# A change to a kernel

A Trainium2 kernel in raw Bass for eight cores. Each change is traced through the code before it is run; then its result is given, and at the end why.

## The inputs

From the reference program:

~~~python
D_MODEL = 1024
BATCH = 8
SEQ = 2048
DEPTH = 2
DEC_BATCH = 128
DEC_SEQ = 1
CHUNK = 128
D_A = D_MODEL
GMLP_HEADS = 4
GMLP_HEAD_DIM = D_A // GMLP_HEADS
D_B = D_MODEL
SSM_GROUP = 16
SSM_GROUPS = D_B // SSM_GROUP
SSM_STATE = 64
D_FF = 4 * D_MODEL
N_IN = 2 * D_A + D_B + 2 * D_MODEL
EPS = 1e-6
def setup_inputs(seed: int = 0) -> dict:
    key = jax.random.key(seed)
    ks = jax.random.split(key, 32)
    f32 = jnp.float32
    nrm = lambda k, shape, s: jax.random.normal(k, shape, f32) * s
    lam_im = jnp.tile(math.pi * jnp.arange(SSM_STATE, dtype=f32)[None, None, :], (DEPTH, SSM_GROUPS, 1))
    return {
        "x_prompt": nrm(ks[0], (BATCH, SEQ, D_MODEL), 1.0),
        "x_sample": nrm(ks[1], (DEC_BATCH, DEC_SEQ, D_MODEL), 1.0),
        "c_prompt": nrm(ks[2], (BATCH, D_MODEL), 1.0),
        "c_sample": nrm(ks[3], (DEC_BATCH, D_MODEL), 1.0),
        "state_ssm_re": nrm(ks[4], (DEPTH, DEC_BATCH, SSM_GROUPS, SSM_STATE), 0.5),
        "state_ssm_im": nrm(ks[5], (DEPTH, DEC_BATCH, SSM_GROUPS, SSM_STATE), 0.5),
        "w_ada": nrm(ks[6], (DEPTH, D_MODEL, 6 * D_MODEL), 0.5 * D_MODEL ** -0.5),
        "b_ada": nrm(ks[7], (DEPTH, 6 * D_MODEL), 0.01),
        "g_norm1": 1.0 + nrm(ks[8], (DEPTH, D_MODEL), 0.05),
        "g_norm2": 1.0 + nrm(ks[9], (DEPTH, D_MODEL), 0.05),
        "w_in": nrm(ks[10], (DEPTH, D_MODEL, N_IN), D_MODEL ** -0.5),
        "g_v": 1.0 + nrm(ks[11], (DEPTH, D_A), 0.05),
        "w_spatial": nrm(ks[12], (DEPTH, GMLP_HEADS, CHUNK, CHUNK), CHUNK ** -0.5),
        "b_spatial": 1.0 + nrm(ks[13], (DEPTH, GMLP_HEADS, CHUNK), 0.1),
        "lam_re": -0.5 * jnp.exp(nrm(ks[14], (DEPTH, SSM_GROUPS, SSM_STATE), 0.05)),
        "lam_im": lam_im,
        "log_dt": jax.random.uniform(ks[15], (DEPTH, SSM_GROUPS), f32, math.log(1e-3), math.log(1e-1)),
        "b_re": nrm(ks[16], (DEPTH, SSM_GROUPS, SSM_STATE, SSM_GROUP), (2 * SSM_GROUP) ** -0.5),
        "b_im": nrm(ks[17], (DEPTH, SSM_GROUPS, SSM_STATE, SSM_GROUP), (2 * SSM_GROUP) ** -0.5),
        "c_re": nrm(ks[18], (DEPTH, SSM_GROUPS, SSM_GROUP, SSM_STATE), (2 * SSM_STATE) ** -0.5),
        "c_im": nrm(ks[19], (DEPTH, SSM_GROUPS, SSM_GROUP, SSM_STATE), (2 * SSM_STATE) ** -0.5),
        "d_skip": nrm(ks[20], (DEPTH, D_B), 1.0),
        "w_glu": nrm(ks[21], (DEPTH, D_B, D_B), D_B ** -0.5),
        "b_glu": nrm(ks[22], (DEPTH, D_B), 0.01),
        "w_out": nrm(ks[23], (DEPTH, D_MODEL, D_MODEL), D_MODEL ** -0.5),
        "w_ff1": nrm(ks[24], (DEPTH, D_MODEL, D_FF), D_MODEL ** -0.5),
        "w_ff2": nrm(ks[25], (DEPTH, D_FF, D_MODEL), D_FF ** -0.5),
        "g_final": 1.0 + nrm(ks[26], (D_MODEL,), 0.05),
    }
~~~

## The kernel

This version passes the check below. Parts that the changes do not touch are left out, as marked.

~~~python
import numpy as np
import contextlib
import concourse.bass as bass
import concourse.mybir as mybir
from concourse.bass_utils import run_bass_kernel_spmd
F32 = mybir.dt.float32
BF16 = mybir.dt.bfloat16
I32 = mybir.dt.int32
AF = mybir.ActivationFunctionType
ALU = mybir.AluOpType
D = 1024
NT = 2064
TT = [(0, 416), (416, 416), (832, 416), (1248, 416), (1664, 400)]
TU = [(0, 512), (512, 512), (1024, 512), (1536, 512), (2048, 16)]
UP = [0, 1, 2, 3, 4]
DOWN = [4, 3, 2, 1, 0]
DEPTH = 2
# ... lines 18 to 22 left out
        self.sem = sem
        self.n = 0
        self.seen = seen
        self.now = {}
    def one(self, key=None):
        self.n += 1
        self.now[key] = self.n
        return 1
    def dma(self, key=None):
        self.n += 16
        self.now[key] = self.n
        return 16
    def at(self, key):
        return self.seen[key] if self.seen else 1
# ... lines 37 to 40 left out
    def wait_ge(self, sig, value):
        if value > self.met.get(sig, 0):
            self.h.wait_ge(sig.sem, value)
            self.met[sig] = value
# ... lines 45 to 50 left out
    def take(self, e, sig, key):
        b = self.n % 8
        self.n += 1
        if self.user[b] is not None:
            old, k = self.user[b]
            e.wait_ge(old, old.at(k))
        self.user[b] = (sig, key)
        self.holding[key] = self.tiles[b]
        return self.tiles[b]
def advance(steps, n):
    for _ in range(n):
        next(steps, None)
# ... lines 63 to 88 left out
def build_once(seen):
# ... lines 90 to 113 left out
    Bre_d = din("Bre", [DEPTH, 128, 512])
    Bim_d = din("Bim", [DEPTH, 128, 512])
    Cre_d = din("Cre", [DEPTH, 128, 512])
    Cim_d = din("Cim", [DEPTH, 128, 512])
# ... lines 118 to 127 left out
    tc_d = dscratch("tctab", [DEPTH, 8, 128, 2560], BF16)
# ... lines 129 to 131 left out
    x32 = sb("x32", [128, 8 * NT], F32)
    hb = sb("hb", [128, 8 * NT], BF16)
    bA = sb("bA", [128, 8 * NT], BF16)
    bB = sb("bB", [128, 8 * NT], BF16)
    wts = sb("wts", [128, NWS, 8, 512], BF16)
    arena = sb("arena", [128, 2048], F32)
    aux = sb("aux", [128, 2080], F32)
    tb = sb("tb", [128, 4, 512], BF16)
# ... lines 140 to 143 left out
    epsb = sb("epsb", [128, 1], F32)
# ... lines 145 to 156 left out
    pst = [st.enter_context(nc.psum_tensor("ps%d" % i, [128, 512], F32)) for i in range(8)]
    nrm = [aux[:, 416 * i:416 * i + 416] for i in range(2)]
# ... lines 159 to 165 left out
    Hst = x32[:, 8256:16448].bitcast(BF16).rearrange("p (g r a i w) -> p g r a i w", g=32, r=2, a=4, i=32)
# ... lines 167 to 173 left out
    h0b = hb[:, 0:1024].rearrange("p (g r t) -> p g r t", g=32, r=2)
    vs_bf = arena[0:16, 1536:2048].bitcast(BF16)
    E = [arena[:, 256 * i:256 * i + 256] for i in range(8)]
    Ec = [arena[:, 0:1024].rearrange("p (k i n) -> p i k n", k=4, i=4)[:, i, :, :] for i in range(4)]
# ... lines 178 to 187 stand in the diff
        sigs[name] = Sig(st.enter_context(nc.semaphore(name)), seen.setdefault(name, {}))
        return sigs[name]
    mm_done = sig("mm_done")
    act_done = sig("act_done")
    dve_done = sig("dve_done")
# ... lines 193 to 201 left out
    sin_ld = sig("sin_ld")
    cin_ld = sig("cin_ld")
    tab_st = [sig("tab_st%d" % i) for i in range(4)]
# ... lines 205 to 214 left out
    banks = Banks(pst)
    pst_of = banks.holding
# ... lines 217 to 219 left out
        t0, tn = TT[ti]
# ... lines 221 to 229 left out
    AR, AI, CR, CI, A8R, A8I, ABR, ABI = (s5c[:, i, :] for i in range(8))
    LAST = {"S": 4, "V": 16, "U": 4, "GA": 4, "GB": 4, "GLU": 4, "OUT": 0, "fu0": 0}
    def half_units(name):
        return [(m, ti) for half in range(2) for ti in UP for m in range(4 * half, 4 * half + 4)]
    def wsrc(key):
# ... lines 235 to 238 left out
        if name in ("U", "V", "S", "GA", "GB"):
            base = {"U": 0, "V": 1024, "S": 2048, "GA": 3072, "GB": 4096}[name]
# ... lines 241 to 259 left out
    def _(h):
# ... lines 261 to 273 left out
        def ada(l, b):
# ... lines 275 to 277 left out
            bank = banks.take(e, dve_done, ("mod", l, b))
# ... lines 279 to 282 left out
            ins.then_inc(mm_done.sem, mm_done.one(("mod", l, b)))
        def stat(N, ti):
            t0, tn = TT[ti]
            bank = banks.take(e, act_done, ("rms", N, ti))
# ... lines 287 to 291 left out
            ins.then_inc(mm_done.sem, mm_done.one(("st", N, ti)))
# ... lines 293 to 295 left out
                e.wait_ge(dve_done, dve_done.at(("hs", N)))
        def s_tile(l, slots, ti, m0=0, m1=8):
# ... lines 298 to 304 stand in the diff
            hb_ready(("n2", l), ti)
            for m in range(8):
                bank = banks.take(e, act_done, ("fu0", l, m, ti))
                project(bank, slots[m // 4], m % 4, hb, t0, tn, ("fu0", l, m, ti))
        def out_tile(l, slots, ti):
            t0, tn = TT[ti]
            e.wait_ge(dve_done, dve_done.at(("GLU", l, 7, ti)))
            for m in range(8):
                bank = banks.take(e, dve_done, ("OUT", l, m, ti))
                project(bank, slots[m // 4], m % 4, bB, t0, tn, ("OUT", l, m, ti))
        def fd3_tile(l, slots, ti):
            t0, tn = TT[ti]
            e.wait_ge(dve_done, dve_done.at(("fu3", l, 7, ti)))
            for m in range(8):
                bank = banks.take(e, dve_done, ("fd3", l, m, ti))
# ... lines 320 to 358 left out
        def states(l):
            if l:
                e.wait_ge(gw_ld, gw_ld.at(l))
# ... lines 362 to 368 stand in the diff
                bq = [banks.take(e, act_done if q % 2 == 0 else dve_done, ("Q", l, k, q)) for q in range(4)]
                for j in range(8):
                    for ri in range(2):
                        for q in range(4):
# ... lines 373 to 376 left out
                            if j == 7 and ri == 1:
                                ins.then_inc(mm_done.sem, mm_done.one(("Q", l, k, q)))
            bq = [banks.take(e, dve_done, ("ssm", l, q)) for q in range(4)]
            for k in range(8):
                for ri in range(2):
                    for q in range(4):
# ... lines 383 to 385 left out
                        if k == 7 and ri == 1:
                            ins.then_inc(mm_done.sem, mm_done.one(("ssm", l, q)))
        def v_half(l, cb):
            s = weights(("V", l, cb))
            for i in range(17):
                rows = 128 if i < 16 else 16
                bank = banks.take(e, act_done, ("V", l, cb, i))
# ... lines 393 to 396 left out
        def mix(l, m, ti):
            t0, tn = TU[ti]
            hh = m // 2
            bank = banks.take(e, dve_done, ("mix", l, m, ti))
# ... lines 401 to 409 left out
            ins.then_inc(mm_done.sem, mm_done.one(("mix", l, m, ti)))
        def u_half(l, half):
            s = weights(("U", l, half))
            units = [(m, ti) for ti in UP for m in range(4 * half, 4 * half + 4)]
            for n in range(len(units) + 2):
                if n < len(units):
                    m, ti = units[n]
                    t0, tn = TU[ti]
                    bank = banks.take(e, act_done, ("U", l, m, ti))
# ... lines 419 to 421 left out
        def gate_half(l, name, half):
            s = weights((name, l, half))
            for ti in UP:
                t0, tn = TT[ti]
                for m in range(4 * half, 4 * half + 4):
                    bank = banks.take(e, act_done, (name, l, m, ti))
# ... lines 428 to 432 left out
        def kernel_of(l, k):
            s = weights(("tc", l, k))
            W, Bb = tc_view(s)
            bank = banks.take(e, act_done, ("zs", l, k - 1)) if k else banks.take(e, dve_done, ("ktd", l, 0))
# ... lines 437 to 441 left out
            ins.then_inc(mm_done.sem, mm_done.one(("kt", l, k)))
            kt_bank[l, k] = bank
            return s
        def s5_out(l, s0):
            s = s0
            for k in range(8):
# ... lines 448 to 457 left out
                for b in range(4):
                    for tau in range(2 * b + 2):
                        lo = max(tau, 2 * b)
# ... lines 461 to 467 stand in the diff
                            for q in range(4):
                                p = slice(32 * q, 32 * q + 32)
                                ins = h.matmul(yb[b][p, 256 * i2:256 * i2 + 256], lhsT=W[:, 2 * b + i2 + 1, q, ri, :],
                                               rhs=Hst[:, 4 * k + q, ri, :, :, :].rearrange("p a i w -> p a w i"),
                                               start=False, stop=False, skip_group_check=True, tile_position=(0, 32 * q))
                    ins.then_inc(mm_done.sem, mm_done.one(("y", l, k, b)))
# ... lines 474 to 484 left out
                ins.then_inc(mm_done.sem, mm_done.one(("y", l, k, 4)))
                s = s_next
        def glu_half(l, half):
            s = weights(("GLU", l, half))
            for ti in UP:
                t0, tn = TT[ti]
                for m in range(4 * half, 4 * half + 4):
                    e.wait_ge(act_done, act_done.at(("zs", l, 7)))
                    bank = banks.take(e, act_done, ("GLU", l, m, ti))
                    project(bank, s, m % 4, bA, t0, tn, ("GLU", l, m, ti))
        def up_half(l, name, half):
            s = weights((name, l, half))
            for ti in UP:
                t0, tn = TT[ti]
                for m in range(4 * half, 4 * half + 4):
                    bank = banks.take(e, act_done, (name, l, m, ti))
                    project(bank, s, m % 4, hb, t0, tn, (name, l, m, ti))
        def down_half(l, name, half):
            s = weights((name, l, half))
            g = int(name[2])
            for ti in UP:
                t0, tn = TT[ti]
                e.wait_ge(dve_done, dve_done.at(("fu%d" % g, l, 7, 0 if g == 0 else ti)))
                for m in range(4 * half, 4 * half + 4):
                    bank = banks.take(e, dve_done, (name, l, m, ti))
# ... lines 510 to 540 left out
    def coef_act(e, h, l):
# ... lines 542 to 544 left out
        h.activation(out=sml(2), in_=sml(2), func=AF.Exp).then_inc(act_done.sem, act_done.one(("dt", l)))
        e.wait_ge(dve_done, dve_done.at(("lr", l)))
        h.activation(out=sml(5), in_=sml(3), func=AF.Exp).then_inc(act_done.sem, act_done.one(("er", l)))
        e.wait_ge(dve_done, dve_done.at(("ang", l)))
        h.activation(out=arena[:, 96 * 8:96 * 10], in_=arena[:, 96 * 8:96 * 10], func=AF.Sin, scale=6.28318).then_inc(
            act_done.sem, act_done.one(("sin", l)))
        e.wait_ge(dve_done, dve_done.at(("coef", l)))
        for i in range(4):
            h.dma_start(out=ac_d[l, :, i, :], in_=sml(12 + i)[0:64, 32:96]).then_inc(ac_st.sem, ac_st.dma(l))
# ... lines 554 to 562 stand in the diff
                G = (E0[5], E0[6])
            else:
                e.wait_ge(dve_done, dve_done.at(("wc", 0, 1, tau)))
                G = (E0[2], E0[3]) if tau % 2 == 0 else (E0[0], E0[1])
            for g2 in range(2):
                for ri in range(2):
                    expand(h, v[:, :, :, ri, 16 * g2:16 * g2 + 16], G[ri], g2 + (2 if ri == 1 and tau >= 0 else 0)).then_inc(
# ... lines 570 to 577 stand in the diff
            e.wait_ge(dve_done, dve_done.at(("gw", 0, 1, tau)))
            G = (Ec0[6], Ec0[7]) if tau % 2 == 0 else (Ec0[2], Ec0[3])
            for g2 in range(2):
                for ri in range(2):
                    expand(h, GW[:, :, tau, ri, 64 * g2:64 * g2 + 64], G[ri], 4 + g2).then_inc(act_done.sem, act_done.one(("gw", 0, 1, tau)))
            yield
    def gen_act(e, h, l):
        n_out = [0]
        def stage_slot():
            i = n_out[0] % 2
            n_out[0] += 1
# ... lines 589 to 595 stand in the diff
        yield
        for part, hf in (("s", 0), ("c", 0), ("c", 1), ("s", 1)):
            cols = slice(256 * hf, 256 * hf + 256)
            if part == "s":
                if hf == 0:
                    e.wait_ge(ac_st, ac_st.at(l))
                    e.wait_ge(dve_done, dve_done.at(("powers", l)))
                else:
                    e.wait_ge(dve_done, dve_done.at(("gw", l, 1, 7)))
                    e.wait_ge(act_done, act_done.at(("gw", l, 1, 7)))
                for i, src in enumerate((Bre_d, Bim_d, Cre_d, Cim_d)):
                    h.dma_start(out=E[i], in_=src[l, :, cols]).then_inc(sin_ld.sem, sin_ld.dma((l, hf)))
                for tau in range(-1, 9):
                    i, slot = stage_slot()
                    v = slot.rearrange("p (g r m) -> p g r m", g=16, r=2)
                    if tau < 0:
                        e.wait_ge(dve_done, dve_done.at(("bb", l, hf)))
                        G = (E[5], E[6])
                    else:
                        e.wait_ge(sin_ld, sin_ld.at((l, hf)))
                        e.wait_ge(dve_done, dve_done.at(("wc", l, hf, tau)))
# ... lines 617 to 621 left out
                            ins.then_inc(act_done.sem, act_done.one(("wc", l, hf, tau)))
                    e.wait_ge(act_done, act_done.at(("wc", l, hf, tau)))
                    base = 2304 if tau < 0 else 256 * tau
# ... lines 625 to 627 left out
            else:
# ... lines 629 to 634 left out
                for g in range(8):
                    src = ac_d[l:l + 1, 8 * g + 4 * hf:8 * g + 4 * hf + 4, :, :].rearrange("o k i n -> o (k i n)")
# ... lines 637 to 639 left out
                for tau in range(8):
                    e.wait_ge(dve_done, dve_done.at(("gw", l, hf, tau)))
                    G = (Ec[6], Ec[7]) if tau % 2 == 0 else (Ec[2], Ec[3])
                    i, slot = stage_slot()
# ... lines 644 to 646 left out
                            expand(h, v[:, :, ri, 64 * g2:64 * g2 + 64], G[ri], 4 + g2).then_inc(act_done.sem, act_done.one(("gw", l, hf, tau)))
                    e.wait_ge(act_done, act_done.at(("gw", l, hf, tau)))
                    h.dma_start(out=gw_d[4 * hf:4 * hf + 4, :, 256 * tau:256 * tau + 256].rearrange("k p n -> p k n"),
                                in_=slot.rearrange("p (k n) -> p k n", k=4)).then_inc(tab_st[i].sem, tab_st[i].dma("gw"))
                    yield
    def gen_dve(e, h, l, parts):
        def sml(i):
            return arena[:, 96 * i:96 * i + 96]
        def last():
            e.wait_ge(dve_done, dve_done.n)
        def tt(out, in0, in1, op, key=None):
            h.tensor_tensor(out=out, in0=in0, in1=in1, op=op).then_inc(dve_done.sem, dve_done.one(key))
# ... lines 659 to 668 left out
        def cmul(o_re, o_im, s_re, s_im, f_re, f_im, t1, t2, key):
            tt(o_im, s_re, f_im, ALU.mult)
            tt(o_re, s_im, f_re, ALU.mult)
            n = dve_done.n
            tt(t1, s_re, f_re, ALU.mult)
            tt(t2, s_im, f_im, ALU.mult)
            e.wait_ge(dve_done, n)
            tt(o_im, o_im, o_re, ALU.add)
            last()
            tt(o_re, t1, t2, ALU.subtract, key)
        def coefficients():
# ... lines 680 to 726 left out
            h.tensor_copy(out=A8R, in_=a_r[:, 0:32]).then_inc(dve_done.sem, dve_done.one())
            h.tensor_copy(out=A8I, in_=a_i[:, 0:32]).then_inc(dve_done.sem, dve_done.one())
# ... lines 729 to 731 left out
            h.tensor_copy(out=ABR, in_=A8R).then_inc(dve_done.sem, dve_done.one())
            h.tensor_copy(out=ABI, in_=A8I).then_inc(dve_done.sem, dve_done.one())
# ... lines 734 to 736 left out
        for part, hf in parts:
# ... lines 738 to 740 left out
            elif part == "s":
                if l:
                    v = [x.rearrange("p (g h) -> p g h", g=16) for x in E]
                    f = [s5c[:, i, 16 * hf:16 * hf + 16].unsqueeze(2).to_broadcast([128, 16, 16]) for i in range(4)]
                else:
                    v = E0
# ... lines 747 to 753 stand in the diff
                for tau in range(1, 9):
                    (sr, si), (o_r, o_i) = ((v[2], v[3]), (v[0], v[1])) if tau % 2 else ((v[0], v[1]), (v[2], v[3]))
                    e.wait_ge(act_done, act_done.at(("wc", l, hf, tau - 2)))
                    last()
                    cmul(o_r, o_i, sr, si, f[0], f[1], v[4], v[7], ("wc", l, hf, tau))
                    yield
            else:
                e.wait_ge(cin_ld, cin_ld.at((l, hf)))
# ... lines 762 to 764 left out
                a_re, a_im, c_re, c_im, b_re, b_im, g_re, g_im = Ec if l else Ec0
# ... lines 766 to 783 left out
    def _(h):
# ... lines 785 to 787 left out
        def own(key):
            e.wait_ge(act_done, act_done.at(key))
# ... lines 790 to 796 left out
        def done(ins, key):
            ins.then_inc(act_done.sem, act_done.one(key))
# ... lines 799 to 801 left out
        def norm_squares(N, order, j):
            ti = order[j]
            t0, tn = TT[ti]
# ... lines 805 to 812 stand in the diff
                else:
                    name, l = ("OUT", N[1]) if N[0] == "n2" else ("fd3", N[1] - 1)
                    e.wait_ge(dve_done, dve_done.at(("x", name, l, 4) if ti == 4 else (name, l, k, ti)))
                done(h.activation(out=bufk(hb, k, t0, tn), in_=xt(ti)[:, k, :], func=AF.Square), ("sq", N, ti, k))
        def norm_root(N, order, j):
            ti = order[j]
            t0, tn = TT[ti]
            e.wait_ge(mm_done, mm_done.at(("st", N, ti)))
            if j >= 2:
                e.wait_ge(dve_done, dve_done.at(("nd", N, order[j - 2])))
# ... lines 823 to 829 stand in the diff
            sh, sc = (0, 8) if N[0] == "n1" else (24, 32)
            hc = hcols(ti)
            for k in range(8):
                e.wait_ge(dve_done, dve_done.at(("xr", N, ti, k)))
                done(h.activation(out=bufk(hb, k, t0, hc), in_=tmp[(8 * j + k) % 3][:, 0:hc], func=AF.Identity, scale=mod[:, sc + k, 0:1],
# ... lines 835 to 844 stand in the diff
            t0, tn = TT[ti]
            e.wait_ge(mm_done, mm_done.at((name, l, m, ti)))
            slot = tb_slot((name, l, m, ti))
            done(h.activation(out=slot[:, 0:tn], in_=pst_of[name, l, m, ti][:, 0:tn], func=AF.Relu), (name, l, m, ti))
# ... lines 849 to 851 left out
        def states(l):
# ... lines 853 to 855 left out
            e.wait_ge(dve_done, dve_done.at(("nd", ("n1", l), 4)))
            for k in range(8):
                for q in (0, 2):
                    e.wait_ge(mm_done, mm_done.at(("Q", l, k, q)))
                    done(h.activation(out=states_of(k, q), in_=pst_of["Q", l, k, q][:].rearrange("p (r w i) -> p r w i", w=2, i=32), func=AF.Copy),
                         ("Q", l, k, q))
        def v_square(l, cb, i):
            rows = 128 if i < 16 else 16
            src = vtm[:, 1024 * i + 512 * cb:1024 * i + 512 * cb + 512] if i < 16 else vs32[:, 512 * cb:512 * cb + 512]
# ... lines 865 to 870 stand in the diff
                    e.wait_ge(mm_done, mm_done.at(("V", l, cb, i)))
                    p = pst_of["V", l, cb, i]
                    c = slice(512 * cb, 512 * cb + 512)
                    if i < 16:
                        if i == 8 and cb == 0:
                            e.wait_ge(ss_st, ss_st.at(l))
                        done(h.activation(out=vtm[:, 1024 * i + 512 * cb:1024 * i + 512 * cb + 512], in_=p[:, :], func=AF.Gelu_apprx_tanh),
# ... lines 878 to 883 stand in the diff
                    if before:
                        v_square(l, *before)
# ... lines 886 to 889 left out
        def scaled_matrices(l, half, ti):
            e.wait_ge(dve_done, dve_done.at(("WI", l)))
            e.wait_ge(dve_done, dve_done.at(("nd", ("n1", l), 4)))
            for C in range(4 * ti, 4 * ti + 4):
                if half:
                    e.wait_ge(mm_done, mm_done.at(("mix", l, 3, ti)))
                done(h.activation(out=wsR[:, C, :, :], in_=wsm[:, 2 * half:2 * half + 2, :], func=AF.Identity, scale=vrs[:, C:C + 1]),
                     ("wsR", l, half, C))
        def u_stage(l):
            for half in range(2):
                scaled_matrices(l, half, 0)
                for ti in UP:
                    if ti < 3:
                        scaled_matrices(l, half, ti + 1)
                    t0, tn = TU[ti]
                    for m in range(4 * half, 4 * half + 4):
# ... lines 906 to 919 stand in the diff
        def kernel_evac(l, k):
            e.wait_ge(mm_done, mm_done.at(("kt", l, k)))
            e.wait_ge(pool_done, pool_done.at(("zero", l)))
            for q in range(4):
                p = slice(32 * q, 32 * q + 32)
                done(h.activation(out=KTx[p, k % 4, 1:8, 32 * q:32 * q + 32], in_=kt_bank[l, k][p, 32:256].rearrange("p (t m) -> p t m", t=7),
# ... lines 926 to 932 stand in the diff
                    done(h.activation(out=place(k, 2 * b, 2), in_=pst_of["z", l, k, b][:].rearrange("p (i b c) -> p i b c", i=2, b=16),
                                      func=AF.Gelu_apprx_tanh), ("z", l, k, b))
                e.wait_ge(mm_done, mm_done.at(("y", l, k, 4)))
                done(h.activation(out=bA[:, k * NT + 2048:k * NT + 2064], in_=pst_of["zs", l, k][:, 256:272], func=AF.Gelu_apprx_tanh),
                     ("zs", l, k))
        def glu_stage(l):
            for m, ti in half_units("GLU"):
                t0, tn = TT[ti]
                e.wait_ge(mm_done, mm_done.at(("GLU", l, m, ti)))
                slot = tb_slot(("GLU", l, m, ti))
                done(h.activation(out=slot[:, 0:tn], in_=pst_of["GLU", l, m, ti][:, 0:tn], func=AF.Sigmoid,
                                  bias=vec_sb[:, l, 72 + m:73 + m]), ("GLU", l, m, ti))
        def between(N, order, after):
# ... lines 946 to 953 left out
            norm_b(N, order, 4)
# ... lines 955 to 962 stand in the diff
        done(h.activation(out=cs_bf[:], in_=c_sb, func=AF.Silu), "cs")
        coef_act(e, h, 0)
        N = ("n1", 0)
        norm_a(N, UP, 0)
        e.wait_ge(const_ld, const_ld.at("all"))
        for_states, for_features = first_act_s(e, h), first_act_c(e, h)
        advance(for_states, 3)
        advance(for_features, 6)
        norm_b(N, UP, 0)
        advance(for_features, 2)
# ... lines 973 to 984 stand in the diff
            u_stage(l)
            ga_stage(l)
# ... lines 987 to 992 stand in the diff
            gen = gen_act(e, h, l + 1) if l + 1 < DEPTH else iter(())
            n = 0
            for name in FFN[1:7]:
                for m, ti in half_units(name):
# ... lines 997 to 1008 left out
    def _(h):
        e = Eng(h)
        def last():
            e.wait_ge(dve_done, dve_done.n)
        def own(key):
            e.wait_ge(dve_done, dve_done.at(key))
        def done(ins, key=None):
            ins.then_inc(dve_done.sem, dve_done.one(key))
        def tt(out, in0, in1, op, key=None):
            done(h.tensor_tensor(out=out, in0=in0, in1=in1, op=op), key)
        def modulation(l, b):
            m0 = 4 * b
            e.wait_ge(mm_done, mm_done.at(("mod", l, b)))
            tt(mod[:, m0:m0 + 4, :], pst_of["mod", l, b][:, 0:68].rearrange("p (m n) -> p m n", n=17),
               vec_sb[:, l, m0:m0 + 4].unsqueeze(2).to_broadcast([128, 4, 17]), ALU.add, ("mod", l, b))
            if b in (2, 3, 8, 9):
                g0 = 48 + m0 - 8 if b < 4 else 56 + m0 - 32
                last()
                done(h.scalar_tensor_tensor(out=mod[:, m0:m0 + 4, :], in0=mod[:, m0:m0 + 4, :], scalar=1.0,
                                            in1=vec_sb[:, l, g0:g0 + 4].unsqueeze(2).to_broadcast([128, 4, 17]), op0=ALU.add, op1=ALU.mult),
                     ("scale", l, b))
        def norm(N, order, j):
# ... lines 1031 to 1048 stand in the diff
                last()
                tt(smp[:], xt(4)[:, :, 384:400], r[:, 384:400].unsqueeze(1).to_broadcast([128, 8, 16]), ALU.mult)
# ... lines 1051 to 1055 left out
        def resid_unit(name, l, gate, m, ti):
# ... lines 1057 to 1059 left out
            e.wait_ge(mm_done, mm_done.at((name, l, m, ti)))
# ... lines 1061 to 1067 left out
        def resid_tile(name, l, gate, ti):
# ... lines 1069 to 1071 left out
                resid_unit(name, l, gate, m, ti)
            if ti == 4:
# ... lines 1074 to 1083 stand in the diff
            for i in range(5):
                if l:
                    e.wait_ge(xs_st[i], xs_st[i].at(l - 1))
            for k in range(8):
                for q in (1, 3):
                    e.wait_ge(mm_done, mm_done.at(("Q", l, k, q)))
                    done(h.tensor_copy(out=states_of(k, q), in_=pst_of["Q", l, k, q][:].rearrange("p (r w i) -> p r w i", w=2, i=32)), ("Q", l, k, q))
        def sample_states(l):
            e.wait_ge(pool_done, pool_done.at(("hT", l)))
            v = lambda t: t.rearrange("p (k q n) -> p q k n", k=8, q=4)
            for q in range(4):
                e.wait_ge(mm_done, mm_done.at(("ssm", l, q)))
                tt(v(Ssm)[:, q], pst_of["ssm", l, q][:, 0:256].rearrange("p (k n) -> p k n", k=8), v(h0f)[:, q], ALU.add, ("ssm", l, q))
        def scan(l):
            v = lambda i: arena[:, 512 * i:512 * i + 512].rearrange("p (g r b) -> p g r b", g=32, r=2)
            Hs, T13, T24 = v(0), v(1), v(2)
            Qb = [Hst[:, :, :, :, i, :] for i in range(32)]
# ... lines 1101 to 1106 stand in the diff
            for i in range(1, 32):
                last()
                tt(T13, Hs, bc(A8R, 8), ALU.mult)
                yield
# ... lines 1111 to 1125 left out
            for b in range(1, 8):
# ... lines 1127 to 1137 left out
                tt(Cc[:, :, 1, :], Ta[:, :, 1, :], Tb[:, :, 0, :], ALU.add)
                yield
            if l:
                e.wait_ge(sp_st, sp_st.at(l - 1))
# ... lines 1142 to 1165 stand in the diff
            tt(wsm[:], wsm[:], tmask[:].unsqueeze(1).to_broadcast([128, 4, 128]), ALU.mult, ("wsm", l))
        def v_finish(l):
            e.wait_ge(act_done, act_done.at(("vq", l, 1, 16)))
            tt(vrs[:], vss[:, 0, :], vss[:, 1, :], ALU.add)
# ... lines 1170 to 1179 left out
        def u_mixed(l, m, ti):
# ... lines 1181 to 1183 left out
            e.wait_ge(mm_done, mm_done.at(("mix", l, m, ti)))
# ... lines 1185 to 1277 left out
        N = ("n1", 0)
        advance(gen_dve(e, h, 0, [("a", 0)]), 1)
        for_states, for_features = gen_dve(e, h, 0, [("s", 1)]), gen_dve(e, h, 0, [("c", 1)])
# ... lines 1281 to 1284 left out
            modulation(0, b)
        norm(N, UP, 0)
# ... lines 1287 to 1294 stand in the diff
            def mod_due():
                if later:
                    modulation(l, later.pop(0))
            mask_matrices(l)
            states(l)
            sample_states(l)
# ... lines 1301 to 1307 stand in the diff
            mod_due()
            u_half(l, 1, chain)
            mod_due()
            ga_half(l, 0, chain)
# ... lines 1312 to 1343 left out
    def _(h):
        e = Eng(h)
        def tt(out, in0, in1, op, key=None):
            e.wait_ge(pool_done, pool_done.n)
            h.tensor_tensor(out=out, in0=in0, in1=in1, op=op).then_inc(pool_done.sem, pool_done.one(key))
# ... lines 1349 to 1366 left out
                cast_ld.sem, cast_ld.dma(("bias", l)))
        def advanced_samples(l):
            v = lambda t: t.rearrange("p (g r t) -> p g r t", g=32, r=2)
            bc = lambda f: f.unsqueeze(2).unsqueeze(3).to_broadcast([128, 32, 2, 16])
# ... lines 1371 to 1394 left out
    def _(h):
# ... lines 1396 to 1400 left out
        h.dma_start(out=c_sb, in_=cT.rearrange("(k p) n -> p k n", p=128)).then_inc(cs_ld.sem, cs_ld.dma("cs"))
        h.dma_start(out=xt(0), in_=cols(xT3, 0)).then_inc(x_ld[0].sem, x_ld[0].dma("first"))
        for o, i in ((vec_sb[:], vecs.rearrange("l p n -> p l n")), (msk[:], msk_d), (ident[:], ident_d), (gfin_sb[:], gfin)):
            h.dma_start(out=o, in_=i).then_inc(const_ld.sem, const_ld.dma("all"))
        e.wait_ge(ac_st, ac_st.at(0))
        e.wait_ge(dve_done, dve_done.at(("powers", 0)))
        for g in range(8):
            src = ac_d[0:1, 8 * g:8 * g + 8, :, :].rearrange("o k i n -> o (k i n)")
            h.dma_start(out=arena[16 * g:16 * g + 16, :], in_=src.to_broadcast([16, 2048])).then_inc(car_ld.sem, car_ld.dma(0))
        e.wait_ge(w_ld[2], w_ld[2].at(("ada", 0, 2)))
        h.dma_start(out=xt(1), in_=cols(xT3, 1)).then_inc(x_ld[1].sem, x_ld[1].dma("first"))
        e.wait_ge(w_ld[0], w_ld[0].at(("ada", 0, 3)))
# ... lines 1413 to 1420 stand in the diff
            if l:
                e.wait_ge(mm_done, mm_done.at(("fd3", l - 1, 7, 4)))
                for i in range(2):
                    e.wait_ge(tab_st[i], tab_st[i].at("gw"))
                h.dma_start(out=GW.rearrange("p k t r m -> p k (t r m)"), in_=gw_d.rearrange("k p n -> p k n")).then_inc(gw_ld.sem, gw_ld.dma(l))
                e.wait_ge(act_done, act_done.at(("wsR", l - 1, 1, 15)))
            h.dma_start(out=wsm[:], in_=wsT[l].rearrange("h s t -> s h t")).then_inc(ws_ld.sem, ws_ld.dma(l))
            e.wait_ge(dve_done, dve_done.at(("nd", ("n1", l), 4)))
# ... lines 1429 to 1431 left out
            h.dma_start(out=h0f, in_=h0_d[l]).then_inc(h0_ld.sem, h0_ld.dma(l))
            e.wait_ge(mm_done, mm_done.at(("ssm", l, 3)))
            h.dma_start(out=gv16, in_=gvb[l]).then_inc(gv_ld.sem, gv_ld.dma(l))
            e.wait_ge(dve_done, dve_done.at(("ssm", l, 3)))
            h.dma_start(out=ss_o[l], in_=Ssm).then_inc(ss_st.sem, ss_st.dma(l))
            e.wait_ge(dve_done, dve_done.at(("vs32", l)))
            h.dma_start(out=gv_o[l], in_=vs32).then_inc(gv_st.sem, gv_st.dma(l))
            e.wait_ge(dve_done, dve_done.at(("chn", l)))
            h.dma_start(out=sp_o[l], in_=chn[:]).then_inc(sp_st.sem, sp_st.dma(l))
            src = xs3 if l else xT3
            e.wait_ge(mm_done, mm_done.at(("y", l, 7, 4)))
# ... lines 1443 to 1451 left out
        for ti in UP:
# ... lines 1453 to 1487 left out
    state = lambda a: a.reshape(DEPTH, 32, 2, 64).transpose(0, 2, 3, 1).reshape(DEPTH, 128, 32)
# ... lines 1489 to 1516 left out
        m.update(xT=xT, cT=cT, h0=h0)
# ... lines 1518 to 1538 left out
~~~

## The check

Each version is built for the chip and then run in the instruction-level simulator with its race detector on. The run must end, and the outputs must be finite and agree with the reference within bounds. A version can fail by a data race, a semaphore race, a deadlock, NaN or inf, wrong values, a read of memory that it has not written, or a refusal by the build. The simulator fills memory that was never written with NaN and refuses most reads of bytes that still belong to an earlier tile. The race detector takes semaphore waits and drains, with what follows from them, as order. Queue order serves between TensorE's matmuls and transposes, except in the row-tile case below; on another engine it does not order a compute instruction's write after an earlier compute instruction's read, whatever the distance. It also counts as data races, when nothing orders them, two engines on one PSUM bank and 32-partition quadrant, reads included; two matmuls from different row tiles of one tiling mode into one bank and quadrant; and two Pool instructions in which different Q7 cores both read or both write the same 16 partitions, the cores being counted from each operand's start partition. A wait on an engine's compute instruction covers its earlier compute instructions. Most reads of SBUF or PSUM bytes last written under another tensor's name are refused, padding included.

## Change 1, to the kernel above

~~~diff
--- before.py
+++ after.py
@@ -178,10 +178,12 @@
     Ec += [t.rearrange("p (k n) -> p k n", k=4) for t in E[4:]]
     late_x = [x32[:, 13312 + 512 * i:13824 + 512 * i].rearrange("p (k n) -> p k n", k=8) for i in range(6)]
     late_h = [hb[:].bitcast(F32).rearrange("p (k n) -> p k n", k=8)[:, :, 624 + 64 * i:688 + 64 * i] for i in range(2)]
-    late_h4 = [hb[:].bitcast(F32).rearrange("p (k n) -> p k n", k=8)[:, :, 832 + 64 * i:896 + 64 * i] for i in range(3)]
-    late_a4 = bA[:].bitcast(F32).rearrange("p (k n) -> p k n", k=8)[:, :, 896:960]
-    late_slot = [bA[:].rearrange("p (k n) -> p k n", k=8)[:, :, 1248 + 256 * i:1504 + 256 * i] for i in range(2)]
-    E0 = [t.rearrange("p k (q h) -> p k q h", q=4) for t in late_x[0:4] + late_h4 + [late_a4]]
+    late_a = [bA[:].bitcast(F32).rearrange("p (k n) -> p k n", k=8)[:, :, 624 + 64 * i:688 + 64 * i] for i in range(6)]
+    in_tb = [tb[:, 2 * i:2 * i + 2, :].rearrange("p a n -> p (a n)").bitcast(F32).rearrange("p (k n) -> p k n", k=8) for i in range(2)]
+    B0 = [t.rearrange("p k (q h) -> p k q h", q=4) for t in late_x[0:2]]
+    E0 = [t.rearrange("p k (q h) -> p k q h", q=4) for t in late_a[0:2] + in_tb + late_a[2:6]]
+    slot_x = [x32[:, 13312 + 1024 * i:14336 + 1024 * i].bitcast(BF16).rearrange("p (k n) -> p k n", k=8) for i in range(2)]
+    slot_arena = [arena[:, 1024 * i:1024 * i + 1024].bitcast(BF16).rearrange("p (k n) -> p k n", k=8) for i in range(2)]
     Ec0 = [arena[:].rearrange("p (k i n) -> p i k n", k=8, i=4)[:, i, :, :] for i in range(4)] + late_x[4:6] + late_h
     sigs = {}
     def sig(name):
@@ -298,7 +300,7 @@
             t0, tn = TT[ti]
             hb_ready(("n1", l), ti)
             for m in range(m0, m1):
-                bank = banks.take(e, dve_done if l == 0 and m % 2 else act_done, ("S", l, m, ti))
+                bank = banks.take(e, act_done if l else dve_done, ("S", l, m, ti))
                 project(bank, slots[m // 4], m % 4, hb, t0, tn, ("S", l, m, ti))
         def fu0_tile(l, slots, ti):
             t0, tn = TT[ti]
@@ -362,7 +364,7 @@
             else:
                 e.wait_ge(act_done, act_done.at(("gw", 0, 1, 7)))
             for k in range(8):
-                if l == 0 and k % 2:
+                if l == 0:
                     e.wait_ge(dve_done, dve_done.at(("S", l, k, 4)))
                 else:
                     e.wait_ge(act_done, act_done.at(("S", l, k, 4)))
@@ -461,7 +463,7 @@
                         n = 2 * b + 2 - lo
                         h.matmul(yb[b][:, 256 * (lo - 2 * b):512].rearrange("p (i b c) -> p i b c", i=n, b=16), lhsT=KTx[:, k % 4, tau, :],
                                  rhs=place(k, lo - tau, n), start=(tau == 0), stop=(tau == 0), skip_group_check=(tau > 0))
-                e.wait_ge(dve_done, dve_done.at(("chain", l)))
+                e.wait_ge(act_done, act_done.at(("state", l, 31)))
                 for b in range(4):
                     for i2 in range(2):
                         for ri in range(2):
@@ -554,9 +556,13 @@
     def first_act_s(e, h):
         for tau in range(-1, 9):
             i = (tau + 1) % 2
-            v = late_slot[i].rearrange("p k (q r m) -> p k q r m", q=4, r=2)
+            slot = slot_x[i] if tau < 2 else slot_arena[i]
+            v = slot.rearrange("p k (q r m) -> p k q r m", q=4, r=2)
             if tau > 0:
                 e.wait_ge(tab_st[i], tab_st[i].n)
+            if tau == 2:
+                e.wait_ge(dve_done, dve_done.at(("gw", 0, 1, 7)))
+                e.wait_ge(act_done, act_done.at(("gw", 0, 1, 7)))
             e.wait_ge(sin_ld, sin_ld.at((0, 1)))
             if tau < 0:
                 e.wait_ge(dve_done, dve_done.at(("bb", 0, 1)))
@@ -570,8 +576,10 @@
                         act_done.sem, act_done.one(("wc", 0, 1, tau)))
             e.wait_ge(act_done, act_done.at(("wc", 0, 1, tau)))
             base = 2304 if tau < 0 else 256 * tau
-            h.dma_start(out=tc_d[0, :, :, base:base + 256].rearrange("k p n -> p k n"), in_=late_slot[i]).then_inc(
+            h.dma_start(out=tc_d[0, :, :, base:base + 256].rearrange("k p n -> p k n"), in_=slot).then_inc(
                 tab_st[i].sem, tab_st[i].dma(("tc", 0)))
+            if tau < 2:
+                tab_st[i].now["x"] = tab_st[i].n
             yield
     def first_act_c(e, h):
         for tau in range(8):
@@ -589,7 +597,8 @@
             if n_out[0] > 2:
                 e.wait_ge(tab_st[i], tab_st[i].n)
             return i, aux_b[:, 1024 * i:1024 * i + 1024]
-        e.wait_ge(dve_done, dve_done.at(("chain", l - 1)))
+        e.wait_ge(dve_done, dve_done.at(("state", l - 1, 31)))
+        e.wait_ge(act_done, act_done.at(("state", l - 1, 31)))
         e.wait_ge(mm_done, mm_done.at(("fu0", l - 1, 7, 0)))
         h.dma_start(out=arena[:, 0:288], in_=lam_d[l]).then_inc(lam_ld.sem, lam_ld.dma(l))
         coef_act(e, h, l)
@@ -747,7 +756,8 @@
                     f = [s5c[:, i, :].rearrange("p (k q) -> p k q", q=4).unsqueeze(3).to_broadcast([128, 8, 4, 16]) for i in range(4)]
                 e.wait_ge(sin_ld, sin_ld.at((l, hf)))
                 last()
-                cmul(v[5], v[6], v[0], v[1], f[2], f[3], v[4], v[7], ("bb", l, hf))
+                b_re, b_im = v[0:2] if l else B0
+                cmul(v[5], v[6], b_re, b_im, f[2], f[3], v[4], v[7], ("bb", l, hf))
                 dve_done.now["wc", l, hf, 0] = dve_done.n
                 yield
                 yield
@@ -805,8 +815,6 @@
             if N == ("n1", 0) and ti == 3:
                 own(("gw", 0, 1, 7))
                 e.wait_ge(dve_done, dve_done.at(("gw", 0, 1, 7)))
-            if N == ("n1", 0) and ti == 4:
-                own(("wc", 0, 1, 8))
             for k in range(8):
                 if N == ("n1", 0):
                     e.wait_ge(x_ld[ti], x_ld[ti].at("first"))
@@ -823,7 +831,9 @@
             if j == 0 and N[0] == "n1" and N[1]:
                 for i in range(2):
                     e.wait_ge(tab_st[i], tab_st[i].at(("tc", 1)))
-            done(h.activation(out=nrm[j % 2][:, 0:tn], in_=pst_of["rms", N, ti][:, 0:tn], func=AF.Sqrt, bias=epsb[:, 0:1]), ("rms", N, ti))
+            done(h.activation(out=nrm[j % 2][:, 0:tn], in_=pst_of["rms", N, ti][:, 0:tn], func=AF.Ln, bias=epsb[:, 0:1]), ("rms", N, ti))
+            own(("rms", N, ti))
+            done(h.activation(out=nrm[j % 2][:, 0:tn], in_=nrm[j % 2][:, 0:tn], func=AF.Exp, scale=-0.5), ("rstd", N, ti))
         def norm_b(N, order, j):
             ti = order[j]
             t0, tn = TT[ti]
@@ -835,10 +845,7 @@
                                   bias=mod[:, sh + k, 0:1]), ("h", N, ti, k))
         def s_evac(l, ti):
             t0, tn = TT[ti]
-            if l == 0 and ti >= 3:
-                for i in range(2):
-                    e.wait_ge(tab_st[i], tab_st[i].at(("tc", 0)))
-            for m in range(0, 8, 1 if l else 2):
+            for m in range(8):
                 e.wait_ge(mm_done, mm_done.at(("S", l, m, ti)))
                 done(h.activation(out=bufk(bA, m, t0, tn), in_=pst_of["S", l, m, ti][:, 0:tn], func=AF.Copy), ("S", l, m, ti))
         def up_evac(name, l, m, ti):
@@ -865,6 +872,9 @@
             own(("vg", l, cb, i))
             done(h.activation(out=tb[0:rows, (17 * cb + i) % 4, :], in_=src, func=AF.Square, accum_out=vss[0:rows, cb, i:i + 1]), ("vq", l, cb, i))
         def v_stage(l):
+            if l == 0:
+                own(("wc", 0, 1, 8))
+                e.wait_ge(dve_done, dve_done.at(("wc", 0, 1, 8)))
             before = None
             for cb in range(2):
                 for i in range(17):
@@ -878,6 +888,8 @@
                              ("vg", l, cb, i))
                     else:
                         e.wait_ge(dve_done, dve_done.at(("wc", l, 1, 8)))
+                        for j in range(2):
+                            e.wait_ge(tab_st[j], tab_st[j].at(("tc", l)))
                         done(h.activation(out=vs32[:, c], in_=p[0:16, :], func=AF.Gelu_apprx_tanh), ("vg", l, cb, i))
                         done(h.activation(out=vs_bf[:, c], in_=p[0:16, :], func=AF.Gelu_apprx_tanh), ("vgb", l, cb))
                     act_done.now["V", l, cb, i] = act_done.n
@@ -906,14 +918,23 @@
                         e.wait_ge(mm_done, mm_done.at(("U", l, m, ti)))
                         slot = tb_slot(("U", l, m, ti))
                         done(h.activation(out=slot[:, 0:tn], in_=pst_of["U", l, m, ti][:, 0:tn], func=AF.Gelu_apprx_tanh), ("U", l, m, ti))
+        def state_copy(l, i):
+            now = arena[:, 0:512] if i % 2 == 0 else arena[:, 1536:2048]
+            e.wait_ge(dve_done, dve_done.at(("taken", l, i) if i < 31 else ("state", l, 31)))
+            done(h.activation(out=Hst[:, :, :, :, i, :].rearrange("p g r a w -> p (g r a) w"), in_=now.rearrange("p (n w) -> p n w", w=2), func=AF.Copy),
+                 ("state", l, i))
         def ga_stage(l):
-            for m, ti in half_units("GA"):
+            for n, (m, ti) in enumerate(half_units("GA")):
+                if n >= 9 and n % 4 == 1:
+                    state_copy(l, (n - 9) // 4)
                 t0, tn = TT[ti]
                 e.wait_ge(mm_done, mm_done.at(("GA", l, m, ti)))
                 slot = tb_slot(("GA", l, m, ti))
                 done(h.activation(out=slot[:, 0:tn], in_=pst_of["GA", l, m, ti][:, 0:tn], func=AF.Sigmoid), ("GA", l, m, ti))
         def gb_half(l, half):
-            for m, ti in half_units("GB")[20 * half:20 * half + 20]:
+            for n, (m, ti) in enumerate(half_units("GB")[20 * half:20 * half + 20]):
+                if n % 2 == 0:
+                    state_copy(l, 8 + 10 * half + n // 2)
                 t0, tn = TT[ti]
                 e.wait_ge(mm_done, mm_done.at(("GB", l, m, ti)))
                 done(h.activation(out=bufk(sgb, m, t0, tn), in_=pst_of["GB", l, m, ti][:, 0:tn], func=AF.Sigmoid), ("GB", l, m, ti))
@@ -926,7 +947,7 @@
                                   func=AF.Copy), ("kt", l, k))
         def s5_out(l):
             for k in range(8):
-                if k < 7:
+                if 0 < k < 7:
                     kernel_evac(l, k + 1)
                 e.wait_ge(mm_done, mm_done.at(("y", l, k, 3)))
                 for b in range(4):
@@ -955,8 +976,8 @@
             for ti in order[1:]:
                 after(ti)
         h.dma_start(out=arena[:, 0:288], in_=lam_d[0]).then_inc(lam_ld.sem, lam_ld.dma(0))
-        for i, src in enumerate((Bre_d, Bim_d, Cre_d, Cim_d)):
-            h.dma_start(out=late_x[i].rearrange("p k n -> p (k n)"), in_=src[0]).then_inc(sin_ld.sem, sin_ld.dma((0, 1)))
+        for to, src in ((late_x[0], Bre_d), (late_x[1], Bim_d), (in_tb[0], Cre_d), (in_tb[1], Cim_d)):
+            h.dma_start(out=to.rearrange("p k n -> p (k n)"), in_=src[0]).then_inc(sin_ld.sem, sin_ld.dma((0, 1)))
         for i, src in enumerate((Brc_d, Bic_d)):
             h.dma_start(out=late_x[4 + i].rearrange("p k n -> p (k n)"), in_=src[0]).then_inc(cin_ld.sem, cin_ld.dma((0, 1)))
         e.wait_ge(cs_ld, cs_ld.at("cs"))
@@ -973,12 +994,10 @@
         norm_squares(N, UP, 1)
         for j in range(1, 5):
             norm_root(N, UP, j)
+            norm_b(N, UP, j)
             if j < 4:
                 norm_squares(N, UP, j + 1)
-            norm_b(N, UP, j)
-            s_evac(0, j - 1)
-            advance(for_states, (0, 3, 4, 0, 0)[j])
-        s_evac(0, 4)
+                advance(for_states, (0, 2, 3, 2)[j])
         for l in range(DEPTH):
             states(l)
             v_stage(l)
@@ -987,6 +1006,9 @@
             gb_half(l, 0)
             kernel_evac(l, 0)
             gb_half(l, 1)
+            kernel_evac(l, 1)
+            for i in range(28, 32):
+                state_copy(l, i)
             s5_out(l)
             glu_stage(l)
             between(("n2", l), DOWN, lambda ti, l=l: fu0_evac(l, ti))
@@ -1031,18 +1053,15 @@
             ti = order[j]
             t0, tn = TT[ti]
             r = nrm[j % 2][:, 0:tn]
-            e.wait_ge(act_done, act_done.at(("rms", N, ti)))
-            done(h.reciprocal(out=r, in_=r), ("rstd", N, ti))
+            e.wait_ge(act_done, act_done.at(("rstd", N, ti)))
             for k in range(8):
                 n = 8 * j + k
                 if N[0] == "fin":
-                    own(("rstd", N, ti))
                     done(h.scalar_tensor_tensor(out=xt(ti)[:, k, :], in0=xt(ti)[:, k, :], scalar=gfin_sb[:, k:k + 1], in1=r,
                                                 op0=ALU.mult, op1=ALU.mult), ("yo", ti))
                     continue
                 if n >= 3:
                     e.wait_ge(act_done, act_done.at(("h", N, order[(n - 3) // 8], (n - 3) % 8)))
-                own(("rstd", N, ti))
                 tt(tmp[n % 3][:, 0:tn], xt(ti)[:, k, :], r, ALU.mult, ("xr", N, ti, k))
             if N[0] != "fin" and ti == 4:
                 sh, sc = (0, 8) if N[0] == "n1" else (24, 32)
@@ -1074,10 +1093,12 @@
                 resid_samples(name, l, 0, 8)
         def s_evac(ti):
             t0, tn = TT[ti]
-            if ti >= 3:
-                for i in range(2):
-                    e.wait_ge(tab_st[i], tab_st[i].at(("tc", 0)))
-            for m in range(1, 8, 2):
+            if ti == 0:
+                own(("gw", 0, 1, 7))
+            if ti == 3:
+                own(("wc", 0, 1, 8))
+                e.wait_ge(act_done, act_done.at(("wc", 0, 1, 8)))
+            for m in range(8):
                 e.wait_ge(mm_done, mm_done.at(("S", 0, m, ti)))
                 done(h.tensor_copy(out=bufk(bA, m, t0, tn), in_=pst_of["S", 0, m, ti][:, 0:tn]), ("S", 0, m, ti))
         def states(l):
@@ -1101,6 +1122,8 @@
             pair = lambda t: t.rearrange("p g r (a w) -> p g r a w", w=2)
             bc = lambda f, n: f.unsqueeze(2).unsqueeze(3).to_broadcast([128, 32, 2, n])
             e.wait_ge(act_done, act_done.at(("Q", l, 7, 2)))
+            for i in range(2):
+                e.wait_ge(tab_st[i], tab_st[i].at(("tc", l)))
             last()
             done(h.tensor_copy(out=pair(Hs), in_=Qb[0]))
             yield
@@ -1142,24 +1165,25 @@
             last()
             done(h.tensor_copy(out=chn[:].rearrange("p (g r o) -> p g r o", g=32, r=2), in_=Cc), ("chn", l))
             yield
-            for i in range(32):
-                if i < 31:
-                    last()
-                    tt(T13, Hs, bc(A8R, 8), ALU.mult)
-                    yield
-                    tt(T24, Hs, bc(A8I, 8), ALU.mult)
-                    yield
-                    last()
-                    tt(pair(T13), Qb[i], pair(T13), ALU.add)
-                    yield
-                last()
-                done(h.tensor_copy(out=Qb[i], in_=pair(Hs)), ("chain", l))
+            H2 = (Hs, v(3))
+            for i in range(31):
+                now, then = H2[i % 2], H2[(i + 1) % 2]
+                last()
+                tt(T13, now, bc(A8R, 8), ALU.mult)
                 yield
-                if i < 31:
-                    last()
-                    tt(Hs[:, :, 0, :], T13[:, :, 0, :], T24[:, :, 1, :], ALU.subtract)
-                    tt(Hs[:, :, 1, :], T13[:, :, 1, :], T24[:, :, 0, :], ALU.add)
-                    yield
+                tt(T24, now, bc(A8I, 8), ALU.mult)
+                yield
+                last()
+                tt(pair(T13), Qb[i], pair(T13), ALU.add, ("taken", l, i))
+                yield
+                if i:
+                    e.wait_ge(act_done, act_done.at(("state", l, i - 1)))
+                else:
+                    e.wait_ge(mm_done, mm_done.at(("mix", l, 7, 4)))
+                last()
+                tt(then[:, :, 0, :], T13[:, :, 0, :], T24[:, :, 1, :], ALU.subtract)
+                tt(then[:, :, 1, :], T13[:, :, 1, :], T24[:, :, 0, :], ALU.add, ("state", l, i + 1))
+                yield
         def mask_matrices(l):
             e.wait_ge(ws_ld, ws_ld.at(l))
             e.wait_ge(cast_ld, cast_ld.at("mask"))
@@ -1287,8 +1311,9 @@
         advance(for_features, 2)
         for ti in range(1, 5):
             norm(N, UP, ti)
+            advance(for_states, (0, 1, 1, 2, 0)[ti])
             s_evac(ti - 1)
-            advance(for_states, (0, 3, 4, 0, 0)[ti])
+            advance(for_states, (0, 1, 2, 0, 0)[ti])
         s_evac(4)
         for l in range(DEPTH):
             later = list(range(4, 12)) if l == 0 else [10, 11]
@@ -1301,7 +1326,7 @@
             chain = scan(l)
             advance(chain, 50)
             mod_due()
-            advance(chain, 50)
+            advance(chain, 46)
             mod_due()
             v_finish(l)
             u_half(l, 0, chain)
@@ -1413,8 +1438,8 @@
         h.dma_start(out=xt(2), in_=cols(xT3, 2)).then_inc(x_ld[2].sem, x_ld[2].dma("first"))
         e.wait_ge(w_ld[1], w_ld[1].at(("S", 0, 0)))
         h.dma_start(out=xt(3), in_=cols(xT3, 3)).then_inc(x_ld[3].sem, x_ld[3].dma("first"))
-        e.wait_ge(dve_done, dve_done.at(("wc", 0, 1, 8)))
-        e.wait_ge(act_done, act_done.at(("wc", 0, 1, 8)))
+        for i in range(2):
+            e.wait_ge(tab_st[i], tab_st[i].at("x"))
         e.wait_ge(dve_done, dve_done.at(("gw", 0, 1, 7)))
         h.dma_start(out=xt(4), in_=cols(xT3, 4)).then_inc(x_ld[4].sem, x_ld[4].dma("first"))
         for l in range(DEPTH):
~~~

### Trace

1. Hunks in order.
- Views: `late_a` (bA), `in_tb` (tb), `B0` and `slot_x` (x32), `slot_arena` (arena); `E0` is rebuilt.
- PE: S banks at l=0 are released by `dve_done` only; `states` waits DVE for every k; `s5_out` waits ACT `("state", l, 31)`.
- `first_act_s`: slots move to x32, then arena; key `"x"` on `tab_st`.
- `gen_act`: waits state 31 on both engines.
- `gen_dve`: bb reads `B0`.
- ACT norm: Ln then Exp replaces Sqrt plus DVE reciprocal; two waits removed.
- `v_stage`: waits for tb and for arena.
- `state_copy` goes into GA/GB; `kernel_evac(l, 1)` moves earlier.
- ACT and DVE startup order changes; ACT's S evacuation at l=0 moves to DVE.
- `scan`: ping-pong between two arena buffers; 50 becomes 46.
- SP: new waits before `xt(4)`.

2. Shapes. bA as F32 gives 1032 columns per k; `late_a` spans 624..1007, which is bf16 1248..2015. Each `in_tb` is 2*512 bf16 = 512 F32 = 8*64. Each `slot_x` is 1024 F32 = 2048 bf16 = 8*256, and 256 = 4*2*32. `slot_arena` ends at 2048, the arena's end. All fit.

3. First content of E0. C_re and C_im are loaded into `in_tb` (E0[2], E0[3]), and B into `B0`. cmul "bb" reads `B0` and writes E0[5], E0[6] with temporaries E0[4], E0[7]. tau=1 reads E0[2:4] and writes E0[0:2]; tau=2 reads E0[0:2]. Nothing is read before it is written. `sin_ld` still has four loads under one key.

4. Does `slot_x[0]`, which is late_x[0:2] and so `B0`, overwrite B too early? tau=-1 waits `("bb", 0, 1)`, the last op of the cmul, whose inner waits cover its reads of B. Closed. `slot_x[1]` is late_x[2:4], no longer loaded. late_x[4:6], from 15360, is untouched.

5. Slots: tau=-1,0,1 use i=0,1,0; tau=2 uses i=1, arena 1024..2047; tau=3 uses i=0. Each tau>0 waits `tab_st[i].n`. `"x"` ends at 32 for i=0 and 16 for i=1. The next DMA on each semaphore is issued only after that value is met, so SP's wait cannot be met by other increments. Arena is written after DVE and ACT `("gw", 0, 1, 7)`, which cover the Ec0 readers. xt(4) is loaded after both `"x"` values and DVE gw 7, so late_x readers and slot DMAs are finished.

6. Removed waits. `own(("wc",0,1,8))` for ti=4 protected late_h4 in hb, which is gone; late_h (bf16 1248..1503) keeps its ti==3 waits. The old tc waits in S evacuation protected late_slot in bA. Now S tiles 0..2 write columns below 1248, and ti==3 waits wc 8 on DVE and ACT. tb is reused in `v_stage` after wc 8 on both engines.

7. Startup order. ACT states: 3 at first, then 2, 3, 2 = 10, tau -1..8. DVE's in-loop total stays 7: ti=1 does tau 2 and 3, ti=2 does tau 4, then 5 and 6, ti=3 does 7 and 8. DVE tau t waits ACT wc t-2.
- ACT wc 2,3 come before root 2; DVE makes them before norm(2).
- DVE tau 6 waits ACT wc 4, which is after b2 and squares 3; xr of tile 2 was given in norm(2).
- ACT wc 4..6 precede root 3; DVE has 6 before norm(3).
- ACT wc 7,8 precede root 4; DVE has them before norm(4).
No cycle among the two engines. With PE: squares 3 now depends on DVE having passed `s_evac(0)`; formerly ACT itself evacuated S(0) before squares 3, so S(0) is before stat 3 on PE already. Squares 4 and S(1) likewise.

8. Norm. Ln, `own(("rms"...))`, then Exp with scale -0.5 gives (ms+eps)^(-1/2). Completion is waited between the two. DVE waits ACT `("rstd"...)`. The bank release after Ln is right, since Exp reads SBUF. The rewrite of nrm for j>=2 keeps the `nd` wait.

9. Scan. Iteration i reads H2[i%2], stores `("taken", l, i)` after Qb[i] is read, and writes the other buffer. ACT's copy i waits taken i, reads arena 0..511 for even i and 1536..2047 for odd i, matching Hs and v(3). Before writing `then`, DVE waits copy i-1, the last reader of that buffer. At i=0 it waits mix (7,4), which frees vs_bf at 1536. i=31: copy waits `("state", l, 31)`, made at i=30. T13 and T24 are guarded by `last()` at the top. Hst (g r a) merges with strides 512, 256, 64, and 256 by 2 elements match on both sides.

10. Copy count: GA n=9,13,..,37 gives 0..7; GB half 0 gives 8..17; half 1 gives 18..27; then 28..31. All 32 occur once. PE's wait on ACT state 31 covers the earlier copies. `gen_act` and the l=1 loads reuse arena only after state 31.

11. Arena in l=0: scan waits both `tab_st` at ("tc", l) before its first Hs write, and `v_stage` waits them before vs_bf. Closed for slot_arena DMAs.

12. Can ACT and DVE now deadlock in GA/GB? ACT's copy i precedes GA unit 9+4i, one four-yield iteration per four units; DVE's `then` waits ACT. That asks DVE to interleave the chain at about one yield per GA unit; the advances inside `u_half` and `ga_half` are left out. At i=0 the mix wait must not come before DVE has consumed enough mix units; the change 50 to 46 holds the chain back by exactly one four-yield iteration.

13. A sharper case: the bank of `kernel_of(l, 0)` is freed by DVE `("ktd", l, 0)`. If PE places kt 0 between the GB halves, as ACT's `kernel_evac(l, 0)` suggests, the eighth later take, GB half 1 unit 7, needs ktd. ACT has then issued copies up to 21, so DVE must do ktd before `then` of iteration 23, which waits copy 22. Draining the chain entirely before ktd would close a cycle. The DVE lines deciding this (1312 to 1343) are left out, so it stays open.

14. `kernel_evac(l, 1)` before copies 28..31 needs PE's kt 1 before its wait for state 31. `kernel_of(k)` takes the bank named ("zs", l, k-1), used for y(k-1,4), so kt 1 precedes y(0,4). Lines 448 to 457 before the y loop are the likely place, but are left out. ACT's loop skips k=0 and evacuates 2..7 afterwards, each once.

15. Weighing: every printed buffer move has a wait, counts match, and values are equivalent. The riskiest new access is DVE's write of `then` over a state ACT still copies; `e.wait_ge(act_done, act_done.at(("state", l, i - 1)))` closes it. The remaining risk is a deadlock from steps 12 to 14, whose lines are unseen. The forecast is a pass, with deadlock as the main alternative.

Verdict before the run: it passes the check (chance of passing: 62 in 100).

### Result

The version passed the check. It also gave the right result on a Trainium2 chip.

## Why change 1 passed

A near version failed with a data race:

~~~text
RaceCondition: Single-core race (core 0)
WRITE(sb_arena) without proper synchronization with prior op READ(sb_arena) that updates tab_st1 to 80, but this WRITE only waited on tab_st1 >= 64. The prior op is SDMA packets on HWDGE queue of Activation (qActDynamicHW) engines 0,1,2,3,4,5,6,7,8,9,10,11,12,13,14,15 (#20 on engine 0).
Prior Instruction I-15537 : ACT DMACopy out=[dt.bfloat16@tctab_set+2048:[[2560, 128], [327680, 8], [1, 256]]] in=[dt.bfloat16@sb_arena_set+2048:[[4096, 128], [256, 8], [1, 256]]] queue=qActDynamicHW mode=Copy oob_is_err=True cce_op=AluOpType.bypass single_packet=False ant_dge_precooked=True  update:S[tab_st1]+=16
[cut]
~~~

From that version to this one:

~~~diff
--- before.py
+++ after.py
@@ -889,4 +889,6 @@
                     else:
                         e.wait_ge(dve_done, dve_done.at(("wc", l, 1, 8)))
+                        for j in range(2):
+                            e.wait_ge(tab_st[j], tab_st[j].at(("tc", l)))
                         done(h.activation(out=vs32[:, c], in_=p[0:16, :], func=AF.Gelu_apprx_tanh), ("vg", l, cb, i))
                         done(h.activation(out=vs_bf[:, c], in_=p[0:16, :], func=AF.Gelu_apprx_tanh), ("vgb", l, cb))
~~~

The near version breaks in the arena's new role. `slot_arena` stages the tctab stores from tau=2 to 8. Slot 1 is F32 columns 1024..2047, and `vs_bf` is columns 1536..2047 of partitions 0..15. In layer 0 `tab_st[1]` counts the stores of tau=0,2,4,6,8, so it stands at 80 after them.

Before filling the slot for tau=8, ACT waits `tab_st[i].n`, then 64. Nothing there waits for the last store. `own(("wc", 0, 1, 8))` in `v_stage` covers the expands only. In this version, `e.wait_ge(tab_st[j], tab_st[j].at(("tc", l)))` stands before the `vs32` and `vs_bf` writes.

The near version lacks exactly that loop. Its message names the store to tctab offset 2048 (256*8, so tau=8), reading arena from bf16 element 2048, and a write that waited only for 64 where 80 was needed. The writer is cut; since the wait added before ACT's `vs32` and `vs_bf` writes ends the race, it is taken to be one of those two, of which only the view of `vs_bf` is printed. DVE's scan has its own tc wait.

The kernel before staged in `late_slot` in bA, with tc waits in `s_evac`, so the sample writes needed none. The rule is from the message, and the Trainium skill's DMA page agrees that only the full count shows a DMA finished.

The trace in hindsight. The forecast was right. Step 11 decided it: it names the `slot_arena` stores and both waits on ("tc", l), including the one before `vs_bf` that the near version lacks. Step 15 ranked another access as riskiest, DVE's write of `then`; its wait does hold.

Steps 12 to 14 rested on left-out lines: the chain's advances, where `("ktd", l, 0)` falls on DVE, and where kt 1 stands on PE. The run ended, so those deadlocks do not occur in this build; the correct chip result agrees.

To carry over. When staging for DMA stores moves into a buffer that is reused later, check that each engine's first new write there is ordered after the last store, here by waiting for its full semaphore count, itself or through a signal from an engine that has waited for it, since waiting for the instruction that filled the slot, or for the slot's previous store, is not enough.
